# A change to a kernel

A Trainium2 kernel in Tile. Each change is traced through the code before it is run; then its result is given, and at the end why.

## The inputs

From the reference program:

~~~python
D_MODEL = 1024
BATCH = 1
SEQ = 1024
DEPTH = 1
DEC_BATCH = 1
DEC_SEQ = 64
PAST_LEN = 128
CHUNK = 64
PLE_DIM = 256
N_HEADS = 8
QK_NOPE = 64
QK_ROPE = 32
QK_DIM = QK_NOPE + QK_ROPE
V_DIM = 64
Q_LORA = 256
KV_LORA = 256
ROPE_THETA = 10000.0
ATTN_SCALE = QK_DIM ** -0.5
CONV_DIM = 512
CONV_W = 3
N_GROUPS = 4
EXPERTS_PER_GROUP = 8
N_EXPERTS = N_GROUPS * EXPERTS_PER_GROUP
TOP_K = 2
EXPERT_HIDDEN = 256
MOE_BLOCK = 128
Q_BLOCK = 128
EPS = 1e-6
IN_COLS = Q_LORA + KV_LORA + QK_ROPE + 3 * CONV_DIM + 2 * D_MODEL
kernel_name = "mla_shortconv_gated_hier_moe_stream_step"
_drawn_inputs = setup_inputs
def setup_inputs(seed: int = 0) -> dict:
    key = jax.random.key(seed)
    ks = jax.random.split(key, 32)
    L = DEPTH
    return {
        "x_prompt": _normal(ks[0], (BATCH, SEQ, D_MODEL), 1.0),
        "x_sample": _normal(ks[1], (DEC_BATCH, DEC_SEQ, D_MODEL), 1.0),
        "cache_kv_latent": _normal(ks[2], (L, DEC_BATCH, PAST_LEN, KV_LORA), 1.0),
        "cache_k_rope": _normal(ks[3], (L, DEC_BATCH, PAST_LEN, QK_ROPE), 1.0),
        "state_conv": _normal(ks[4], (L, DEC_BATCH, CONV_W - 1, CONV_DIM), 1.0),
        "p_prompt": _normal(ks[5], (L, BATCH, SEQ, PLE_DIM), 1.0),
        "p_sample": _normal(ks[6], (L, DEC_BATCH, DEC_SEQ, PLE_DIM), 1.0),
        "g_mix": _gain(ks[7], (L, D_MODEL)),
        "w_in": _normal(ks[8], (L, D_MODEL, IN_COLS), D_MODEL ** -0.5),
        "g_cq": _gain(ks[9], (L, Q_LORA)),
        "w_uq": _normal(ks[10], (L, Q_LORA, N_HEADS * QK_DIM), Q_LORA ** -0.5),
        "g_qn": _gain(ks[11], (L, QK_NOPE)),
        "g_qr": _gain(ks[12], (L, QK_ROPE)),
        "g_ckv": _gain(ks[13], (L, KV_LORA)),
        "w_ukv": _normal(ks[14], (L, KV_LORA, N_HEADS * (QK_NOPE + V_DIM)), KV_LORA ** -0.5),
        "g_kn": _gain(ks[15], (L, QK_NOPE)),
        "g_kr": _gain(ks[16], (L, QK_ROPE)),
        "w_oa": _normal(ks[17], (L, N_HEADS * V_DIM, D_MODEL), (N_HEADS * V_DIM) ** -0.5),
        "conv_w": _normal(ks[18], (L, CONV_W, CONV_DIM), CONV_W ** -0.5),
        "w_oc": _normal(ks[19], (L, CONV_DIM, D_MODEL), CONV_DIM ** -0.5),
        "w_o": _normal(ks[20], (L, D_MODEL, D_MODEL), D_MODEL ** -0.5),
        "g_ffn": _gain(ks[21], (L, D_MODEL)),
        "w_rg": _normal(ks[22], (L, D_MODEL, N_GROUPS), D_MODEL ** -0.5),
        "b_rg": _normal(ks[23], (L, N_GROUPS), 0.01),
        "w_re": _normal(ks[24], (L, D_MODEL, N_EXPERTS), D_MODEL ** -0.5),
        "b_re": _normal(ks[25], (L, N_EXPERTS), 0.01),
        "w1": _normal(ks[26], (L, N_EXPERTS, D_MODEL, EXPERT_HIDDEN), D_MODEL ** -0.5),
        "w3": _normal(ks[27], (L, N_EXPERTS, D_MODEL, EXPERT_HIDDEN), D_MODEL ** -0.5),
        "w2": _normal(ks[28], (L, N_EXPERTS, EXPERT_HIDDEN, D_MODEL), EXPERT_HIDDEN ** -0.5),
        "g_ple": _gain(ks[29], (L, D_MODEL)),
        "w_pg": _normal(ks[30], (L, D_MODEL, D_MODEL), D_MODEL ** -0.5),
        "w_ple": _normal(ks[31], (L, PLE_DIM, D_MODEL), PLE_DIM ** -0.5),
    }
def setup_inputs(seed=0):
    import zlib
    import numpy as np
    out = dict(_drawn_inputs(seed))
    spreads = {}
    factors = {'g_cq': 5.894,
     'g_qn': 7.779,
     'g_qr': 18.011,
     'g_kn': 5.203,
     'b_rg': 13.626,
     'g_ple': 7.122,
     'b_re': 3.454}
    for name, (base, spread) in spreads.items():
        noise = np.random.default_rng([zlib.crc32(name.encode()), seed]).standard_normal(out[name].shape)
        drawn = base * np.exp(spread * noise) if base else spread * noise
        out[name] = __import__('jax').numpy.asarray(drawn.astype(out[name].dtype))
    for name, factor in factors.items():
        out[name] = (out[name] * factor).astype(out[name].dtype)
    return out
~~~

## The kernel

This version passes the check below. Parts that the changes do not touch are left out, as marked.

~~~python
from contextlib import ExitStack
import concourse.bass as bass
import concourse.tile as tile
from concourse import mybir
from concourse._compat import with_exitstack
F32 = mybir.dt.float32
F32R = mybir.dt.float32r
BF16 = mybir.dt.bfloat16
I32 = mybir.dt.int32
AF = mybir.ActivationFunctionType
OP = mybir.AluOpType
AX = mybir.AxisListType
PSUM = bass.MemoryType.PSUM
T = 1088
NP = 1024
NS = 64
NT = 9
D = 1024
KD = 8
NH = 8
NK = 1216
NKP = 1280
EPS = 1e-6
SCALE = 96 ** -0.5
TB = 384
# ... lines 26 to 31 stand in the diff
NOROW = 2200.0
A2 = 2 * T
@with_exitstack
def body(ctx, tc, a):
    nc = tc.nc
    def pool(name, bufs=1, side=None, space=None):
# ... lines 38 to 43 left out
    def opened(*args, **kw):
        st = ExitStack()
        return st, st.enter_context(pool(*args, **kw))
    def hi(dst, src):
        nc.scalar.copy(dst, src)
    def lo(dst, src, h, eng=None):
        (eng or nc.vector).tensor_tensor(out=dst, in0=src, in1=h.bitcast(F32), op=OP.subtract)
    def mm3(ps, sh, sl, mh, ml, first, last):
        r = nc.tensor.matmul(ps, sh, mh, start=first, stop=False)
# ... lines 53 to 58 stand in the diff
        return raw
    def split(p, raw, shape, tag, bufs, eng=None):
        h = p.tile(shape, F32R, name=tag + "h", tag=tag + "h", bufs=bufs)
        l = p.tile(shape, F32R, name=tag + "l", tag=tag + "l", bufs=bufs)
        hi(h, raw)
        lo(l, raw, h[:], eng)
# ... lines 65 to 75 stand in the diff
    nc.gpsimd.memset(mhalf, -0.5)
    dram = ctx.enter_context(tc.tile_pool(name="dram", bufs=1, space=bass.MemoryType.DRAM))
    gscr = dram.tile([2, 8, 128, T], F32, name="gscr")
    qnd = [dram.tile([4, 128, n, 192], F32, name=f"qnd{n}{j}") for j, n in enumerate((4, 4, 1))]
    knd = [dram.tile([4, 128, n, 128], F32, name=f"knd{n}{j}") for j, n in enumerate((4, 4, 2))]
    ycd = dram.tile([8, 128, T - TB], F32, name="ycd")
    wsd = dram.tile([16, 2, 128, KD * 128], F32, name="wsd")
    vd = dram.tile([NH, 128, 10, 128], F32, name="vd")
    x1d = dram.tile([T, D], F32, name="x1d")
    h2d = dram.tile([T, D], F32, name="h2d")
    Yd = dram.tile([A2, D], F32, name="Yd")
    psA, pb = opened("pb", bufs=8, space=PSUM)
    def bank():
        return pb.tile([128, 512], F32, name="bk", tag="bk")
    hbs, hbp = opened("hTB")
    hB = [hbp.tile([128, KD, T - TB], F32R, name=f"hTB{n}") for n in "hl"]
    hs, hp = opened("hTA")
    hA = [hp.tile([128, KD, TB], F32R, name=f"hTA{n}") for n in "hl"]
# ... lines 94 to 99 left out
    zTh = zp.tile([128, 4, T], F32R, name="zTh")
    zTl = zp.tile([128, 4, T], F32R, name="zTl")
# ... lines 102 to 104 left out
    def g_load(g):
        wraw[g] = load(wp, [128, KD, 128], a["wing"][g], "w", 2)
    def g_split(g):
        wsp[g] = split(wp, wraw.pop(g), [128, KD, 128], "w", 2)
    def g_mm(ps, o, n, w, src, k0, k1, nk):
        xh, xl = src(o, n)
        r = [mm3(ps[:, :n], w[0][:, k], w[1][:, k], xh[:, k], xl[:, k], k == 0, k == nk - 1) for k in range(k0, k1)]
        return r[0]
    UW = T + 4
# ... lines 114 to 120 left out
    def ev_c(ct):
        csb = cp.tile([128, T], F32, name="csb", bufs=1)
# ... lines 123 to 161 left out
    xt_, hx_, rs_ = {}, {}, {}
    def A0(i):
        xt_[i] = load(xp, [128, D], a["x"][ROW0[i]:ROW0[i] + 128], "xt", 3)
    def A1(i):
        junk = xp.tile([128, D], F32, name="junk")
        ss = xp.tile([128, 1], F32, name="ss", bufs=3)
        nc.scalar.activation(junk, xt_[i], AF.Square, accum_out=ss)
        rs_[i] = xp.tile([128, 1], F32, name="rs", bufs=3)
# ... lines 170 to 188 left out
    def C(i):
        l0 = LO[i]
        c0 = ROW0[i] + l0
        n = 128 - l0
        for b in range(2):
            v = hb_[i][b].rearrange("p (j n) -> p j n", j=4)[:, :, l0:]
            xh, xl = hT(c0, n)
            hh = xh[:, 4 * b:4 * b + 4]
# ... lines 197 to 368 left out
    def L_stat(i):
        p1, p2 = st3[i]
        ss = lp.tile([128, 3], F32, name="ss3", bufs=2)
# ... lines 372 to 376 left out
        rs = lp.tile([128, 3], F32, name="rs3", bufs=2)
        rstd_c(rs, ss, cnorm[:, 16:19], 3)
        st3[i] += [rs, cq, ltk]
    def L_norm(i):
        p1, p2, rs, cq, ltk = st3[i]
        l0 = LO[i]
# ... lines 383 to 397 left out
        ps, ps2 = bank(), bank()
# ... lines 399 to 403 left out
    def L_ev(i):
        ps, ps2 = st3.pop(i)
        l0 = LO[i]
# ... lines 407 to 424 left out
    def q_a(i):
        xh, xl = cqT.pop(i)
        qn = hwp.tile([128, NH, 96], F32, name="qn")
        ss = hwp.tile([128, 16], F32, name="ssq")
# ... lines 429 to 436 left out
        rs = hwp.tile([128, 16], F32, name="rsq")
        rstd_c(rs, ss, cnorm[:, 0:16], 16)
        st4["q", i] = (ps2, rs, qn)
    def q_b(i):
        ps2, rs, qn = st4.pop(("q", i))
# ... lines 442 to 455 left out
    def kv_a(i):
# ... lines 457 to 465 left out
        ss = hwp.tile([128, 8], F32, name="ssk")
        nc.vector.tensor_reduce(out=ss, in_=kn, axis=AX.X, op=OP.add)
        rs = hwp.tile([128, 8], F32, name="rsk")
# ... lines 469 to 477 left out
    def kv_b(i):
        p, rs, kn = st4.pop(("k", i))
# ... lines 480 to 489 left out
    def fg_mm(j, c, k0):
# ... lines 491 to 496 left out
        first = g_mm(fps[j], o, n, fw[j], hT, k0, k0 + 2, KD)
        if pace:
            tc.add_manual_dep(first.ins, pace[-1].name,
# ... lines 500 to 598 left out
        ps = pT.tile([128, 512], F32, name="tp")
# ... lines 600 to 609 left out
        ps = pT.tile([128, 512], F32, name="tp")
# ... lines 611 to 620 left out
    UN = []
# ... lines 622 to 630 left out
    def u_S(u):
        h, i = UN[u]
        par = h % 2
        c0, nk, r0, _ = geo(i)
        nch = 1 if nk <= 512 else 2
        w = nk // nch
        ps = pS.tile([128, 2, 512], F32, name="S")
# ... lines 638 to 708 left out
    def u_out(h, po, c0, n):
# ... lines 710 to 714 left out
        nc.vector.tensor_tensor(out=aT[j][g, c0:c0 + n], in0=tmp[g, :n], in1=po[g, :n], op=OP.add)
# ... lines 716 to 723 left out
    for u in range(-3, NU + 1):
        if 0 <= u < NU:
            u_T(u)
        if u + 3 < NU:
            h3, i3 = UN[u + 3]
            first = u == -3 or UN[u + 2][0] != h3
            if first:
                while todo:
                    todo.pop(0)()
            u_S(u + 3)
            u_max(u + 3)
            if first and h3 + 1 < NH:
# ... lines 736 to 742 left out
        if todo and u >= 0:
            todo.pop(0)()
# ... lines 745 to 758 left out
    tab = ptab.tile([128, 64], F32, name="tab")
    fxs, fx = opened("flex")
    NHL, NY = 6, 3
# ... lines 762 to 768 stand in the diff
    wdma = []
    def w_dma(dst, src, eng=nc.sync):
        r = eng.dma_start(dst, src)
# ... lines 772 to 775 left out
        wdma.append(r.ins)
    def e_load(e, half=None, eng=nc.sync):
        for s in (0, 1) if half is None else (half,):
            t = slot(EP[e % len(EP)][s], [128, 3072], F32, "eraw")
            for j in range(3):
                w_dma(t[:, 1024 * j:1024 * j + 1024], a["we"][e, :, 3072 * s + 1024 * j:3072 * s + 1024 * j + 1024], eng)
            eraw[e, s] = t
    ys, yp = opened("ya", bufs=2)
    aTh, aTl = [], []
    for j in range(4):
        aTh.append(yp.tile([128, T], F32R, name=f"aTh{j}", bufs=1))
        aTl.append(yp.tile([128, T], F32R, name=f"aTl{j}", bufs=1))
    st6 = {}
    def y_load(d):
        st6["r", d] = load(yp, [128, 4, 128], a["woa"][:, d], "woa", 2)
        for s in range(2):
            st6["g", d, s] = load(yp, [128, T], gscr[s, d], "gm", 4)
    def y_split(d):
        st6["w", d] = split(yp, st6.pop(("r", d)), [128, 4, 128], "woa", 2)
    def y_ev(d, c, ps, o, n):
        mc, ga = st6["g", d, 0], st6["g", d, 1]
        g = ga[:, o:o + n]
# ... lines 798 to 804 stand in the diff
        for j in range(4):
            hi(aTh[j][:, o:o + n], aT[j][:, o:o + n])
            lo(aTl[j][:, o:o + n], aT[j][:, o:o + n], aTh[j][:, o:o + n])
    ats.close()
    lgp = ctx.enter_context(pool("lgp", side="right"))
    lg = lgp.tile([128, NT, 36], F32, name="lg")
    brt = lgp.tile([128, 36], F32, name="brt")
    gates = lgp.tile([128, 2, NT], F32, name="gates")
# ... lines 813 to 820 left out
    gplc = lgp.tile([128, KD], F32, name="gplc")
    M = lgp.tile([128, 2, NT, 32], BF16, name="M")
    rnk = lgp.tile([128, 2, NT], F32, name="rnk")
    slr = lgp.tile([128, 2, NT], F32, name="slr")
    mcf = lgp.tile([128, 32], BF16, name="mcf")
# ... lines 826 to 843 stand in the diff
        w = st6.pop(("w", d))
        for ci, (o, n) in enumerate(MCH):
            ps = bank()
            for k in range(4):
                mm3(ps[:, :n], w[0][:, k], w[1][:, k], aTh[k][:, o:o + n], aTl[k][:, o:o + n], k == 0, k == 3)
# ... lines 849 to 857 left out
            if ci == 2 and d == 4:
                nc.sync.dma_start(brt, a["gsm"][:, 576:612].to_broadcast([128, 36]))
# ... lines 860 to 865 left out
    fx2.append(fx2s.enter_context(pool("flex2")))
    xs2, xp2 = opened("xw")
    wbs, wbp = opened("woB")
# ... lines 869 to 875 stand in the diff
    wr = xp2.tile([128, KD, 36], F32, name="wrt")
    gcf = xp2.tile([128, KD], F32, name="gcf")
    nc.sync.dma_start(gffn, a["gbig"][1:2, :].to_broadcast([128, D]))
# ... lines 879 to 933 stand in the diff
    MCs, mss, prk = {0: None}, {}, {}
    def small(name, *sh, dt=F32, bufs=2):
        return xp2.tile([128] + list(sh), dt, name=name, bufs=bufs)
    def g4(x):
        return x[:, :, None].to_broadcast([128, 4, 8])
    ed = edesc[:, None, :].to_broadcast([128, 4, 8])
    def route1(i):
        gl = lg[:, i, 0:4]
        el = lg[:, i, 4:36].rearrange("p (g e) -> p g e", g=4)
        d1, d2, oh1, oh2, es2 = (small(n, 4, 8, bufs=1) for n in ("d1", "d2", "oh1", "oh2", "es2"))
        wg, wm = small("wg", 4), small("wm", 1)
        wm1, wm2 = small("wm1", 4), small("wm2", 4)
        V_.tensor_reduce(out=m1[:, i], in_=el, axis=AX.X, op=OP.max)
        V_.tensor_reduce(out=gm[:, i:i + 1], in_=gl, axis=AX.X, op=OP.max)
        V_.tensor_tensor(out=d1, in0=el, in1=g4(m1[:, i]), op=OP.is_ge)
        V_.scalar_tensor_tensor(out=wg, in0=gl, scalar=gm[:, i:i + 1], in1=gdesc, op0=OP.is_ge, op1=OP.mult)
        V_.tensor_tensor(out=d1, in0=d1, in1=ed, op=OP.mult)
        V_.tensor_reduce(out=wm, in_=wg, axis=AX.X, op=OP.max)
        V_.tensor_reduce(out=wm1, in_=d1, axis=AX.X, op=OP.max)
        V_.tensor_scalar(out=goh[:, i], in0=gdesc, scalar1=wm, scalar2=val[:, i:i + 1], op0=OP.is_equal, op1=OP.mult)
        V_.tensor_tensor(out=oh1, in0=ed, in1=g4(wm1), op=OP.is_equal)
        V_.scalar_tensor_tensor(out=es2, in0=oh1, scalar=-1e30, in1=el, op0=OP.mult, op1=OP.add)
        V_.tensor_tensor(out=M[:, 0, i].rearrange("p (g e) -> p g e", g=4), in0=oh1, in1=g4(goh[:, i]), op=OP.mult)
        V_.tensor_reduce(out=m2[:, i], in_=es2, axis=AX.X, op=OP.max)
        V_.tensor_tensor(out=d2, in0=es2, in1=g4(m2[:, i]), op=OP.is_ge)
        V_.tensor_tensor(out=d2, in0=d2, in1=ed, op=OP.mult)
        V_.tensor_reduce(out=wm2, in_=d2, axis=AX.X, op=OP.max)
        V_.tensor_tensor(out=oh2, in0=ed, in1=g4(wm2), op=OP.is_equal)
        V_.tensor_tensor(out=M[:, 1, i].rearrange("p (g e) -> p g e", g=4), in0=oh2, in1=g4(goh[:, i]), op=OP.mult)
        ms = small("ms", 32, dt=BF16)
        V_.tensor_tensor(out=ms, in0=M[:, 0, i], in1=M[:, 1, i], op=OP.add)
        mss[i] = ms
        mc = mcf if i == NT - 1 else small("mc", 32, dt=BF16, bufs=3)
        br = small("br", 2, 2, 32, dt=F32R, bufs=1)
        V_.tensor_tensor(out=br, in0=M[:, :, i, None, :].to_broadcast([128, 2, 2, 32]),
                         in1=tok4[:, :, :, i, None].to_broadcast([128, 2, 2, 32]), op=OP.mult)
        prk[i] = br
        if i == 0:
            V_.tensor_copy(mc, ms)
        else:
            V_.tensor_tensor(out=mc, in0=MCs[i], in1=ms, op=OP.add)
        MCs[i + 1] = mc
    def route2(i):
        ps = bank()
        if i:
            nc.tensor.matmul(ps[:, 0:32], oneb, MCs[i], start=True, stop=False)
        nc.tensor.matmul(ps[:, 0:32], trib, mss[i], start=i == 0, stop=True)
        pr = small("pr", 2, 32)
        V_.tensor_tensor(out=pr, in0=M[:, :, i], in1=ps[:, None, 0:32].to_broadcast([128, 2, 32]), op=OP.mult)
        V_.tensor_reduce(out=rnk[:, :, i], in_=pr, axis=AX.X, op=OP.add)
        am = small("am", 2, CAP, dt=F32R, bufs=1)
        for k in range(2):
            V_.tensor_scalar(out=am[:, k], in0=rid[:, 0:CAP], scalar1=rnk[:, k, i:i + 1], scalar2=None,
                             op0=OP.is_equal)
        prk[i] = (am, prk[i])
    def route3(i):
        am, br = prk.pop(i)
        for k in range(2):
            nc.tensor.matmul(tab[:CAP], am[:, k], br[:, k].rearrange("p s e -> p (s e)"), start=(i == 0 and k == 0),
                             stop=(i == NT - 1 and k == 1), skip_group_check=True)
# ... lines 994 to 1014 stand in the diff
    wpx = {}
    def e_hi(e, j):
        if e == NE and j >= NHL:
            for s in range(2):
                if s not in wpx:
                    wpx[s] = slot(SL["p"][s], [128, 3, 1024], F32R, "wpx")
# ... lines 1021 to 1025 left out
        raw = eraw[e, j // 3][:, 1024 * (j % 3):1024 * (j % 3) + 1024]
        if e == NE:
            nc.scalar.activation(h, raw, AF.Copy, scale=gplc[:, j:j + 1])
        else:
            hi(h, raw)
        wsl[e, j] = (h, l, raw)
    def e_lo(e, j, eng=None):
        h, l, raw = wsl[e, j]
        if e == NE:
            nc.vector.scalar_tensor_tensor(out=l, in0=raw, scalar=gplc[:, j:j + 1], in1=h.bitcast(F32), op0=OP.mult,
                                           op1=OP.subtract)
        else:
            lo(l, raw, h, eng)
        wsl[e, j] = (h, l)
# ... lines 1040 to 1058 stand in the diff
    xgs_, xgp = opened("xg")
    xT, ab, act, aT2, yy = {}, {}, {}, {}, {}
    xgs = [xgp.tile([128, D], F32, name=f"xg{j}", bufs=1) for j in range(3)]
    def gather(buf, col):
        nc.gpsimd.indirect_dma_start(out=buf, out_offset=None, in_=h2d[:, :],
                                     in_offset=bass.IndirectOffsetOnAxis(ap=col, axis=0),
                                     bounds_check=T - 1, oob_is_err=False)
    def x_tr(e, buf, b, p, n):
        xTh = p.tile([128, 4, n], F32R, name=f"xTh{b}", bufs=1)
        xTl = p.tile([128, 4, n], F32R, name=f"xTl{b}", bufs=1)
        ps = bank()
        for j in range(4):
            k = 4 * b + j
            nc.tensor.transpose(ps[:, 128 * j:128 * j + n], buf[:n, 128 * k:128 * k + 128], ident[:n, :n])
        v = ps.rearrange("p (j n) -> p j n", j=4)[:, :, 0:n]
        hi(xTh[:, :, 0:n], v)
        lo(xTl[:, :, 0:n], v, xTh[:, :, 0:n])
        xT[e, b] = (xTh, xTl)
    def w13_mm(e, k0, k1, n):
        if k0 == 0:
            ab[e] = bank()
        for k in range(k0, k1):
            h, l = xT[e, k // 4]
            wh, wl_ = wsl[e, k // 2]
            c = slice(512 * (k % 2), 512 * (k % 2) + 512)
            mm3(ab[e][:n], h[:, k % 4, 0:n], l[:, k % 4, 0:n], wh[:, c], wl_[:, c], k == 0, k == KD - 1)
    def act_(e, p, n):
        sa = p.tile([128, 256], F32, name="sa", bufs=1)
        ps = ab.pop(e)
# ... lines 1088 to 1090 left out
    def a_tr(e, p, n):
        ps = bank()
        sa = act.pop(e)
        for j in range(2):
            nc.tensor.transpose(ps[:, 128 * j:128 * j + n], sa[:n, 128 * j:128 * j + 128], ident[:n, :n])
# ... lines 1096 to 1098 left out
        hi(ath[:, :, 0:n], v)
        lo(atl[:, :, 0:n], v, ath[:, :, 0:n])
        aT2[e] = (ath, atl)
    def w2_mm(e, b, p, n):
        if b == 0:
            yy[e] = p.tile([128, D], F32, name="y", bufs=NY)
        h, l = aT2[e]
        c = slice(512 * b, 512 * b + 512)
        ps = bank()
        for k in range(2):
            wh, wl_ = wsl[e, 4 + k]
            mm3(ps[:n], h[:, k, 0:n], l[:, k, 0:n], wh[:, c], wl_[:, c], k == 0, k == 1)
        nc.scalar.copy(yy[e][:n, c], ps[:n])
    def scatter(buf, col):
        nc.gpsimd.indirect_dma_start(out=Yd[:, :], out_offset=bass.IndirectOffsetOnAxis(ap=col, axis=0), in_=buf,
                                     in_offset=None, bounds_check=A2 - 1, oob_is_err=False)
    for e in range(3):
        nc.gpsimd.memset(xgs[e], 0.0)
        gather(xgs[e][:CAP], idx[:CAP, 0, e:e + 1])
    e_load(4, eng=nc.gpsimd)
    e_load(5)
    for j in range(2, 6):
        e_lo(0, j)
    order.close()
    eps_, ep = opened("moe", bufs=2)
    x_tr(0, xgs[0], 0, ep, CAP)
    x_tr(0, xgs[0], 1, ep, CAP)
    scr, pos = ep.tile([128, D], F32, name="y", bufs=NY), [0]
# ... lines 1127 to 1135 left out
    def gate_values():
        gd = small2(NT, 4)
        V_.tensor_tensor(out=gd, in0=lg[:, :, 0:4], in1=gm[:, :, None].to_broadcast([128, NT, 4]), op=OP.subtract)
        nc.scalar.activation(gd, gd, AF.Exp)
        gs = small2(NT)
        V_.tensor_reduce(out=gs, in_=gd, axis=AX.X, op=OP.add)
        p2 = small2(NT)
        V_.tensor_tensor(out=m2, in0=m2, in1=m1, op=OP.subtract)
        V_.tensor_tensor(out=m2, in0=m2, in1=goh, op=OP.mult)
        V_.tensor_reduce(out=p2, in_=m2, axis=AX.X, op=OP.add)
        nc.scalar.activation(p2, p2, AF.Exp)
        V_.scalar_tensor_tensor(out=gs, in0=p2, scalar=1.0, in1=gs, op0=OP.add, op1=OP.mult)
        V_.reciprocal(gates[:, 0], gs)
        V_.tensor_tensor(out=gates[:, 1], in0=gates[:, 0], in1=p2, op=OP.mult)
    def overflow_counts():
        ps = bank()
        nc.tensor.matmul(ps[:, 0:32], oneb, MCs[NT], start=True, stop=True)
        cnt = small2(32)
        V_.tensor_scalar(out=cnt, in0=ps[:, 0:32], scalar1=float(127 - CAP), scalar2=None, op0=OP.add)
        ci = small2(32, dt=I32)
        V_.tensor_copy(ci, cnt)
        V_.tensor_scalar(out=ci, in0=ci, scalar1=7, scalar2=None, op0=OP.arith_shift_right)
# ... lines 1158 to 1161 left out
        V_.tensor_tensor_scan(out=inc, data0=cnt, data1=ov, initial=0.0, op0=OP.mult, op1=OP.add)
        exc = small2(32)
        V_.tensor_tensor(out=exc, in0=inc, in1=ov, op=OP.subtract)
        ove = small2(NOV, 32, dt=BF16)
        V_.tensor_tensor(out=ove[0:1], in0=inc[0:1, None, :].to_broadcast([1, NOV, 32]),
                         in1=ovn[0:1, :, None].to_broadcast([1, NOV, 32]), op=OP.is_le)
        ovf = small2(24)
        V_.memset(ovf[0:1], 0.0)
        V_.tensor_reduce(out=ovf[0:1, 1:NOV + 1], in_=ove[0:1], axis=AX.X, op=OP.add)
        V_.tensor_scalar(out=ovf[0:1], in0=ovf[0:1], scalar1=31.0, scalar2=None, op0=OP.min)
# ... lines 1172 to 1174 left out
        V_.tensor_tensor(out=pr, in0=M.rearrange("p k t e -> p (k t) e"),
                         in1=exc[:, None, :].to_broadcast([128, 2 * NT, 32]), op=OP.mult)
        V_.tensor_reduce(out=slr.rearrange("p k t -> p (k t)"), in_=pr, axis=AX.X, op=OP.add)
        V_.scalar_tensor_tensor(out=slr, in0=slr, scalar=128.0, in1=rnk, op0=OP.mult, op1=OP.add)
        V_.tensor_scalar(out=slr, in0=slr, scalar1=float(1 - CAP), scalar2=None, op0=OP.add)
        V_.scalar_tensor_tensor(out=slr, in0=rnk, scalar=float(CAP), in1=slr, op0=OP.is_ge, op1=OP.mult)
        V_.tensor_scalar(out=slr, in0=slr, scalar1=-1.0, scalar2=None, op0=OP.add)
    gate_values()
    overflow_counts()
    PL = {}
    SL = dict(r=(8, 9), h=(7, 1), l=(0, 2), o=(8, 9, 5), w=(4, 5, 6), p=(3, 4), x=(None, 6, 0, 7, 1, 2, None, 6, 0))
    def pl_load(j):
        n = (T, D)[j]
        t = slot(SL["r"][j], [128, 2, n], F32, "plr")
        for k in range(2):
            w_dma(t[:, k], a[("pT", "wple")[j]][:, k])
        PL["r", j] = t
    def pl_split(j, k):
        n = (T, D)[j]
        if k == 0:
            PL["h", j] = slot(SL["h"][j], [128, 2, n], F32R, "plh")
            PL["l", j] = slot(SL["l"][j], [128, 2, n], F32R, "pll")
        hi(PL["h", j][:, k], PL["r", j][:, k])
# ... lines 1198 to 1213 stand in the diff
        for k in range(n):
            w_dma(t[:, 1024 * k:1024 * k + 1024], a["wpg"][:, 3 * s + k])
        eraw[NE, s] = t
    def late(e):
        if e + 6 < NE:
            e_load(e + 6)
# ... lines 1220 to 1227 left out
    for e in range(NE):
# ... lines 1229 to 1232 left out
        def some(n):
            for _ in range(n):
                if sp:
                    x = sp.pop(0)
# ... lines 1237 to 1244 left out
        if e >= 1:
            w2_mm(e - 1, 0, ep, CAP)
            w2_mm(e - 1, 1, ep, CAP)
            scatter(yy.pop(e - 1)[:CAP], idx[:CAP, 1, e - 1:e])
# ... lines 1249 to 1276 left out
    with tc.For_i(0, nov, 1) as i:
        ev = nc.values_load(ovi[0:1, bass.ds(i + 1, 1)], engines=(mybir.EngineType.SP,), min_val=0, max_val=NE - 1,
                            skip_runtime_bounds_check_because="bounded by a minimum on the chip")
        xgo = op_.tile([128, D], F32, name="xgo", tag="xyo")
        nc.gpsimd.memset(xgo, 0.0)
        rb = op_.tile([128, 128], F32, name="rb")
        V_.tensor_scalar(out=rb, in0=rid, scalar1=bs, scalar2=None, op0=OP.add)
        V_.tensor_scalar(out=bs, in0=bs, scalar1=128.0, scalar2=None, op0=OP.add)
        ps = bank()
# ... lines 1286 to 1291 left out
        V_.tensor_scalar(out=gs, in0=ps[:, 0:2], scalar1=NOROW, scalar2=None, op0=OP.add)
# ... lines 1293 to 1295 left out
        ab["o"] = bank()
        for k in range(KD):
            r = load(op_, [128, 512],
                     a["we"][bass.ds(ev, 1), :, 512 * k:512 * k + 512].rearrange("o p n -> p (o n)"), "ov", 1)
            wh, wl_ = split(op_, r, [128, 512], "ovs", 1)
            h, l = xT["o", k // 4]
            mm3(ab["o"], h[:, k % 4], l[:, k % 4], wh, wl_, k == 0, k == KD - 1)
        act_("o", op_, 128)
        a_tr("o", op_, 128)
        yo = op_.tile([128, D], F32, name="yo", tag="xyo")
        h, l = aT2["o"]
        pso = [bank(), bank()]
        for j in range(2):
            for b in range(2):
                c = 4096 + 1024 * j + 512 * b
                r = load(op_, [128, 512], a["we"][bass.ds(ev, 1), :, c:c + 512].rearrange("o p n -> p (o n)"), "ov", 1)
                wh, wl_ = split(op_, r, [128, 512], "ovs", 1)
                mm3(pso[b], h[:, j], l[:, j], wh, wl_, j == 0, j == 1)
        for b in range(2):
            nc.scalar.copy(yo[:, 512 * b:512 * b + 512], pso[b])
        scatter(yo, gs[:, 1:2])
    ops_.close()
    XY = {}
# ... lines 1319 to 1373 stand in the diff
    for i in range(4, NT):
        ple(i)
        if i == 6:
            f_tr(0)
# ... lines 1378 to 1402 left out
def pack(inp):
# ... lines 1404 to 1408 left out
    kp = lambda m: np.ascontiguousarray(m.reshape(m.shape[0] // 128, 128, m.shape[1]).transpose(1, 0, 2))
    off = [0, 256, 512, 544, 1056, 1568, 2080, 3104, 4128]
    groups = []
    for ct in range(4):
        for s in (4, 5, 3):
            groups.append((off[s] + 128 * ct))
# ... lines 1415 to 1421 left out
    A["wo"] = kp(f("w_o")[0])
# ... lines 1423 to 1425 left out
    A["platT"] = kp(np.ascontiguousarray(f("cache_kv_latent")[0, 0].T))
    A["pkpeT"] = np.ascontiguousarray(f("cache_k_rope")[0, 0].T)
    cl = lambda m: np.ascontiguousarray(m.T.reshape(4, 128, m.shape[0]).transpose(1, 0, 2))
# ... lines 1429 to 1433 left out
    A["gffnT"] = np.ascontiguousarray(f("g_ffn")[0].reshape(8, 128).T)
    A["gpleT"] = np.ascontiguousarray(f("g_ple")[0].reshape(8, 128).T)
    A["wr"] = kp(np.concatenate([f("w_rg")[0], f("w_re")[0]], 1))
# ... lines 1437 to 1442 left out
    A["pT"] = kp(np.ascontiguousarray(p.T))
    inv = (1.0 / (np.float32(10000.0) ** (np.arange(0, 32, 2, dtype=np.float32) / np.float32(32)))).astype(np.float32)
    pos = np.concatenate([np.arange(1024), 128 + np.arange(64)]).astype(np.float32)
    ang = pos[:, None] * inv[None]
    cs = np.concatenate([np.cos(ang), np.sin(ang)], 1).astype(np.float32)
    A["rope"] = np.ascontiguousarray(np.stack([cs[r:r + 128] for r in ROW0], 1))
    A["ident"] = np.eye(128, dtype=np.float32)
# ... lines 1450 to 1456 left out
    qm = np.zeros((16, T), np.float32)
# ... lines 1458 to 1461 left out
    rc[0, 0:4] = 4 - np.arange(4)
    rc[0, 4:12] = 8 - np.arange(8)
    rc[0, 12:140] = np.arange(128)
    rc[0, 140:162] = np.arange(22)
# ... lines 1466 to 1473 stand in the diff
    A["rt"] = rt
    A["tri"] = np.triu(np.ones((128, 128), np.float32), 1)
    A["kmask"] = np.stack([km, 0 * km])
    A["qmask"] = np.stack([qm, 0 * qm])
    return A
OUTS = {"o_y": (T, D), "o_lat": (T, 288), "o_conv": (128, 4, 4)}
def kernel(**inputs):
# ... lines 1481 to 1486 left out
    for name, v in arrays.items():
        v = np.ascontiguousarray(v)
        feed[f"in_{name}_dram"] = v
        aps[name] = nc.dram_tensor(f"in_{name}_dram", v.shape, mybir.dt.from_np(v.dtype), kind="ExternalInput").ap()
    for name, shape in OUTS.items():
        aps[name] = nc.dram_tensor(f"{name}_dram", shape, F32, kind="ExternalOutput").ap()
# ... lines 1493 to 1499 left out
    return (cp(y[:NP], 1, NP, D), cp(y[NP:], 1, NS, D),
            cp(lat[:NP, :256], 1, 1, NP, 256), cp(lat[:NP, 256:], 1, 1, NP, 32), cp(conv[0:2], 1, 1, 2, 512),
            cp(lat[NP:, :256], 1, 1, NS, 256), cp(lat[NP:, 256:], 1, 1, NS, 32), cp(conv[2:4], 1, 1, 2, 512))
~~~

## The check

Each version is built for the chip and then run in the instruction-level simulator with its race detector on. The run must end, and the outputs must be finite and agree with the reference within bounds. A version can fail by a data race, a semaphore race, a deadlock, NaN or inf, wrong values, a read of memory that it has not written, or a refusal by the build. The simulator fills memory that was never written with NaN and refuses most reads of bytes that still belong to an earlier tile. Tile gives a tile its slot at its first write; tiles of one tag take their slots in the order in which the code first writes them, while other ready work may be reordered; a deadlock over slots is found when the kernel is built.

## Change 1, to the kernel above

~~~diff
--- before.py
+++ after.py
@@ -26,6 +26,7 @@
 CH = ((0, 384), (384, 384), (768, 320))
 ROW0 = [128 * i for i in range(8)] + [960]
 LO = [0] * 8 + [64]
+TN = [128] * 8 + [64]
 NE = 32
 CAP = 96
 NOV = 22
@@ -53,6 +54,9 @@
         nc.tensor.matmul(ps, sh, ml, start=False, stop=False)
         nc.tensor.matmul(ps, sl, mh, start=False, stop=last)
         return r
+    def mm2(ps, st, mh, ml, first, last):
+        nc.tensor.matmul(ps, st, mh, start=first, stop=False)
+        nc.tensor.matmul(ps, st, ml, start=False, stop=last)
     def load(p, shape, src, tag, bufs):
         raw = p.tile(shape, F32, name=tag + "_r", tag=tag + "_r", bufs=bufs)
         nc.sync.dma_start(raw, src)
@@ -65,11 +69,11 @@
         return h, l
     def rstd(out, ss, scale, n):
         nc.gpsimd.tensor_scalar(out=out, in0=ss, scalar1=scale, scalar2=EPS, op0=OP.mult, op1=OP.add)
-        nc.gpsimd.tensor_tensor(out=out, in0=out, in1=mhalf[:, :n], op=OP.pow)
+        nc.gpsimd.tensor_tensor(out=out, in0=out, in1=mhalf[:out.shape[0], :n], op=OP.pow)
     def rstd_c(out, ss, cvec, n):
         nc.gpsimd.tensor_tensor(out=out, in0=ss, in1=cvec, op=OP.mult)
         nc.gpsimd.tensor_scalar(out=out, in0=out, scalar1=1.0, scalar2=EPS, op0=OP.mult, op1=OP.add)
-        nc.gpsimd.tensor_tensor(out=out, in0=out, in1=mhalf[:, :n], op=OP.pow)
+        nc.gpsimd.tensor_tensor(out=out, in0=out, in1=mhalf[:out.shape[0], :n], op=OP.pow)
     keep = ctx.enter_context(pool("keep"))
     ident = keep.tile([128, 128], F32, name="ident")
     mhalf = keep.tile([128, 16], F32, name="mhalf")
@@ -762,7 +766,7 @@
     def slot(j, shape, dt, name):
         return (fx if j < 8 else fx2[0]).tile(shape, dt, name=name, tag=f"fx{j}", bufs=1)
     fx2 = []
-    EP = ((0, 1), (2, 3), (8, 9), (4, 5), (6, 7))
+    EP = ((0, 1), (2, 3), (8, 9), (6, 7), (4, 5))
     MCH = ((0, 384), (384, 384), (768, 320))
     mT = [[slot(2 * c + s, [128, KD, 384], F32R, f"mT{c}{s}") for s in range(2)] for c in range(3)]
     eraw, wsl = {}, {}
@@ -798,7 +802,11 @@
         nc.vector.tensor_tensor(out=g, in0=g, in1=ps[:, :n], op=OP.mult)
         nc.gpsimd.tensor_tensor(out=g, in0=g, in1=mc[:, o:o + n], op=OP.add)
         hi(mT[c][0][:, d, 0:n], g)
-        lo(mT[c][1][:, d, 0:n], g, mT[c][0][:, d, 0:n])
+        if c < 2:
+            lo(mT[c][1][:, d, 0:n], g, mT[c][0][:, d, 0:n])
+        else:
+            lo(mT[2][1][:, d, 0:256], g[:, 0:256], mT[2][0][:, d, 0:256])
+            lo(mT[2][0][:, d, 320:384], g[:, 256:320], mT[2][0][:, d, 256:320])
     y_load(0)
     y_split(0)
     for o, n in MCH:
@@ -826,18 +834,22 @@
     trib = lgp.tile([128, 128], BF16, name="trib")
     oneb = lgp.tile([128, 128], BF16, name="oneb")
     nc.vector.memset(oneb, 1.0)
+    nc.vector.memset(lg[:, NT - 1], 0.0)
     was, wap = opened("woA", side="right")
     wo = {}
-    wos = [slot(6 + j, [128, 3, D], F32R, "wos") for j in range(2)]
+    wos = [slot(6 + j, [128, 6, 512], F32R, "wos") for j in range(2)]
     def wo_get(k, p=None):
         raw = load(wap, [128, D], a["wo"][:, k], "wo", 1)
-        if 4 <= k < 7:
-            h, l = wos[(2 * k - 8) // 3][:, (2 * k - 8) % 3], wos[(2 * k - 7) // 3][:, (2 * k - 7) % 3]
-            hi(h, raw)
-            lo(l, raw, h)
-            wo[k] = (h, l)
-        else:
-            wo[k] = split(p or wap, raw, [128, D], f"wo{k}", 1)
+        wo[k] = []
+        for b in range(2):
+            v = raw[:, 512 * b:512 * b + 512]
+            if b == 0 and k < 6:
+                h, l = wos[k // 3][:, 2 * (k % 3)], wos[k // 3][:, 2 * (k % 3) + 1]
+                hi(h, v)
+                lo(l, v, h)
+                wo[k].append((h, l))
+            else:
+                wo[k].append(split(p or wap, v, [128, 512], f"wo{k}{b}", 1))
     y_load(1)
     pend = None
     for d in range(8):
@@ -869,7 +881,8 @@
     gffn = xp2.tile([128, D], F32, name="gffn")
     x1_, rs_, h2_, hb6, prt = {}, {}, {}, {}, {}
     def o_load(i):
-        x1_[i] = load(xp2, [128, D], a["x"][ROW0[i]:ROW0[i] + 128], "x1", 2)
+        x1_[i] = (wbp if i == 6 else xp2).tile([128, D], F32, name="x1", bufs=1 if i == 6 else 2)
+        nc.sync.dma_start(x1_[i][:TN[i]], a["x"][128 * i:128 * i + TN[i]])
     wo_get(7, wbp)
     o_load(0)
     o_load(1)
@@ -879,55 +892,79 @@
     nc.sync.dma_start(wr, a["wr"])
     nc.sync.dma_start(gcf, a["gffnT"])
     nc.vector.tensor_tensor(out=wr, in0=wr, in1=gcf[:, :, None].to_broadcast([128, KD, 36]), op=OP.mult)
+    wrs = xp2.tile([128, KD, 2, 36], F32R, name="wrs")
+    nc.vector.tensor_copy(wrs[:, :, 0], wr)
+    lo(wrs[:, :, 1], wr, wrs[:, :, 0])
+    id2 = xp2.tile([72, 36], F32, name="id2")
+    nc.vector.tensor_tensor(out=id2, in0=ident[0:72, 0:36], in1=ident[0:72, 36:72], op=OP.add)
     tri = xp2.tile([128, 128], F32, name="tri")
     nc.sync.dma_start(tri, a["tri"])
     nc.vector.tensor_copy(trib, tri)
     pso = {}
     def o_mm(i, b, fill):
         c = min(i // 3, 2)
-        r0 = ROW0[i] - MCH[c][0]
+        r0 = 128 * i - MCH[c][0]
         mh, ml = mT[c]
         ps = pso[i, b] = bank()
         for k in range(KD):
-            mm3(ps, mh[:, k, r0:r0 + 128], ml[:, k, r0:r0 + 128], wo[k][0][:, 512 * b:512 * b + 512],
-                wo[k][1][:, 512 * b:512 * b + 512], k == 0, k == KD - 1)
+            wh, wl = wo[k][b]
+            if i < 8:
+                mm3(ps, mh[:, k, r0:r0 + 128], ml[:, k, r0:r0 + 128], wh, wl, k == 0, k == KD - 1)
+            else:
+                mm2(ps, mh[:, k, r0:r0 + 128], wh, wl, k == 0, k == KD - 1)
             for f, *args in fill.get(k, ()):
                 f(*args)
     def o_add(i, b):
         ps = pso.pop((i, b))
         x1 = x1_[i]
         c = slice(512 * b, 512 * b + 512)
-        nc.vector.tensor_tensor(out=x1[:, c], in0=x1[:, c], in1=ps, op=OP.add)
+        n = TN[i]
+        for o in range(0, 128, n):
+            nc.vector.tensor_tensor(out=x1[:n, c], in0=x1[:n, c], in1=ps[o:o + n], op=OP.add)
     def o_sq(i):
         h2 = xp2.tile([128, D], F32, name="h2", bufs=1)
         ss = xp2.tile([128, 1], F32, name="ss4", bufs=2)
-        nc.scalar.activation(h2, x1_[i], AF.Square, accum_out=ss)
+        n = TN[i]
+        nc.scalar.activation(h2[:n], x1_[i][:n], AF.Square, accum_out=ss[:n])
         rs_[i] = xp2.tile([128, 1], F32, name="rs4", bufs=2)
-        rstd(rs_[i], ss, 1.0 / D, 1)
+        rstd(rs_[i][:n], ss[:n], 1.0 / D, 1)
         h2_[i] = h2
     def o_h2(i):
         x1, h2 = x1_[i], h2_.pop(i)
-        r0, l0 = ROW0[i], LO[i]
-        nc.vector.scalar_tensor_tensor(out=h2, in0=x1, scalar=rs_[i], in1=gffn, op0=OP.mult, op1=OP.mult)
-        nc.sync.dma_start(h2d[r0 + l0:r0 + 128], h2[l0:])
-        nc.sync.dma_start(x1d[r0 + l0:r0 + 128], x1[l0:])
+        r0, n = 128 * i, TN[i]
+        nc.vector.scalar_tensor_tensor(out=h2[:n], in0=x1[:n], scalar=rs_[i][:n], in1=gffn[:n], op0=OP.mult,
+                                       op1=OP.mult)
+        nc.sync.dma_start(h2d[r0:r0 + n], h2[:n])
+        nc.sync.dma_start(x1d[r0:r0 + n], x1[:n])
     def o_tr(i, b):
         if b == 0:
-            hb6[i] = xp2.tile([128, KD, 128], F32, name="h2T", bufs=1)
-        ps = bank()
+            hb6[i] = [xp2.tile([128, KD, 128], F32R, name=f"h2T{x}", bufs=1) for x in "hl"]
+        ps, n = bank(), TN[i]
         for j in range(4):
             k = 4 * b + j
-            nc.tensor.transpose(ps[:, 128 * j:128 * j + 128], x1_[i][:, 128 * k:128 * k + 128], ident)
-        nc.scalar.copy(hb6[i][:, 4 * b:4 * b + 4].rearrange("p j n -> p (j n)"), ps)
+            nc.tensor.transpose(ps[:, 128 * j:128 * j + n], x1_[i][:n, 128 * k:128 * k + 128], ident[:n, :n])
+        h, l = (x[:, 4 * b:4 * b + 4, 0:n] for x in hb6[i])
+        v = ps.rearrange("p (j n) -> p j n", j=4)[:, :, 0:n]
+        hi(h, v)
+        lo(l, v, h)
     def o_rt(i, k0, k1):
         if k0 == 0:
             prt[i] = bank()
-        ps = prt[i]
+        ps, n = prt[i], TN[i]
         for k in range(k0, k1):
-            nc.tensor.matmul(ps[:, 0:36], hb6[i][:, k], wr[:, k], start=k == 0, stop=k == KD - 1)
+            nc.tensor.matmul(ps[0:72, 0:n], wrs[:, k].rearrange("p s n -> p (s n)"), hb6[i][0][:, k, 0:n],
+                             start=k == 0, stop=False, skip_group_check=True)
+            nc.tensor.matmul(ps[0:36, 0:n], wrs[:, k, 0], hb6[i][1][:, k, 0:n], start=False, stop=k == KD - 1,
+                             skip_group_check=True)
         if k1 == KD:
-            nc.vector.scalar_tensor_tensor(out=lg[:, i], in0=prt.pop(i)[:, 0:36], scalar=rs_.pop(i), in1=brt,
-                                           op0=OP.mult, op1=OP.add)
+            lgT = xp2.tile([72, 128], F32, name="lgT")
+            nc.scalar.copy(lgT[:, 0:n], prt.pop(i)[0:72, 0:n])
+            prt[i] = lgT
+    def o_lg(i):
+        ps, n = bank(), TN[i]
+        nc.tensor.matmul(ps[:n, 0:36], prt.pop(i)[:, 0:n], id2, start=True, stop=True)
+        nc.vector.scalar_tensor_tensor(out=lg[:n, i], in0=ps[:n, 0:36], scalar=rs_.pop(i)[:n], in1=brt[:n],
+                                       op0=OP.mult, op1=OP.add)
     V_ = nc.vector
     gdesc, edesc, rid, ovn = c1[:, 0:4], c1[:, 4:12], c1[:, 12:140], c1[:, 140:140 + NOV]
     val, tok4 = c2[:, 0], c2[:, 1:5].rearrange("p (k s) t -> p k s t", k=2)
@@ -994,21 +1031,44 @@
     ET = mybir.EngineType
     order = ExitStack()
     order.enter_context(tc.manual_schedule(engines={ET.PE, ET.DVE, ET.Activation, ET.Pool, ET.SP}))
-    for i in range(NT):
+    for i in range(6):
         p = i - 1
         o_mm(i, 0, {} if i == 0 else {
-            **({0: [(route3, i - 2)]} if i >= 2 else {}), 1: [(o_tr, p, 1), (o_h2, p)], 4: [(o_rt, p, 0, 2)],
-            5: [(o_rt, p, 2, 4)], 6: [(o_rt, p, 4, 6)], 7: [(o_rt, p, 6, 8), (route1, p)]})
+            **({0: [(route3, i - 2)]} if i >= 2 else {}), 1: [(o_tr, p, 1), (o_h2, p)], 4: [(o_rt, p, 0, 4)],
+            5: [(o_rt, p, 4, 8)], 7: [(o_lg, p), (route1, p)]})
         o_add(i, 0)
-        if 1 <= i < NT - 1:
+        if 1 <= i:
             o_load(i + 1)
-        if i in (3, 6):
-            e_load(i // 3 - 1)
+        if i == 5:
+            o_load(7)
+        if i == 3:
+            e_load(0)
         if i == 1:
             e_load(2)
         o_mm(i, 1, {**({5: [(route2, p)]} if i >= 1 else {}), 6: [(o_tr, i, 0)]})
         o_add(i, 1)
         o_sq(i)
+    e_load(1)
+    o_mm(6, 0, {0: [(route3, 4)], 1: [(o_tr, 5, 1), (o_h2, 5)], 4: [(o_rt, 5, 0, 4)], 5: [(o_rt, 5, 4, 8)],
+                7: [(o_lg, 5), (route1, 5)]})
+    o_add(6, 0)
+    o_load(8)
+    o_mm(7, 0, {5: [(route2, 5)]})
+    o_add(7, 0)
+    o_mm(8, 0, {0: [(route3, 5)]})
+    o_add(8, 0)
+    e_load(3)
+    o_mm(6, 1, {0: [(o_tr, 6, 0)]})
+    o_add(6, 1)
+    o_sq(6)
+    o_mm(7, 1, {1: [(o_tr, 6, 1), (o_h2, 6)], 4: [(o_rt, 6, 0, 4)], 5: [(o_rt, 6, 4, 8)],
+                7: [(o_lg, 6), (route1, 6), (o_tr, 7, 0)]})
+    o_add(7, 1)
+    o_sq(7)
+    o_mm(8, 1, {1: [(o_tr, 7, 1), (o_h2, 7)], 3: [(o_rt, 7, 0, 4)], 4: [(o_rt, 7, 4, 8)],
+                5: [(o_lg, 7), (route2, 6), (route1, 7), (o_tr, 8, 0)]})
+    o_add(8, 1)
+    o_sq(8)
     wbs.close()
     was.close()
     whs, whp = opened("ewhl", side="right")
@@ -1040,19 +1100,20 @@
     def e_split(e, j):
         e_hi(e, j)
         e_lo(e, j)
-    e_load(3, 0)
     o_tr(NT - 1, 1)
     o_h2(NT - 1)
-    e_load(3, 1)
     e_hi(0, 0)
     e_lo(0, 0, nc.gpsimd)
     o_rt(NT - 1, 0, 8)
-    route3(NT - 2)
+    route3(NT - 3)
+    route2(NT - 2)
+    o_lg(NT - 1)
     route1(NT - 1)
     for j in range(1, 6):
         e_hi(0, j)
     e_lo(0, 1, nc.gpsimd)
     route2(NT - 1)
+    route3(NT - 2)
     route3(NT - 1)
     V_.tensor_scalar(out=idx[:CAP].rearrange("p s e -> p (s e)"), in0=tab[:CAP], scalar1=NOROW, scalar2=None, op0=OP.add)
     xs2.close()
@@ -1198,16 +1259,16 @@
         lo(PL["l", j][:, k], PL["r", j][:, k], PL["h", j][:, k])
     plo = {}
     def ple(i):
-        r0 = ROW0[i]
+        r0, n = 128 * i, TN[i]
         if i % 3 == 0:
             plo[i // 3] = slot(SL["o"][i // 3], [128, 3, D], F32, "plo")
         for b in range(2):
             ps = bank()
             c = slice(512 * b, 512 * b + 512)
             for k in range(2):
-                mm3(ps, PL["h", 0][:, k, r0:r0 + 128], PL["l", 0][:, k, r0:r0 + 128], PL["h", 1][:, k, c],
+                mm3(ps[:n], PL["h", 0][:, k, r0:r0 + n], PL["l", 0][:, k, r0:r0 + n], PL["h", 1][:, k, c],
                     PL["l", 1][:, k, c], k == 0, k == 1)
-            nc.scalar.copy(plo[i // 3][:, i % 3, c], ps)
+            nc.scalar.copy(plo[i // 3][:n, i % 3, c], ps[:n])
     def wpg_load(s):
         n = 3 if s < 2 else 2
         t = slot(SL["w"][s], [128, 1024 * n], F32, "eraw")
@@ -1319,55 +1380,65 @@
     def f_x(i, p=None):
         j = SL["x"][i]
         t = fp.tile([128, 3, D], F32, name="xy") if j is None else slot(j, [128, 3, D], F32, "xy")
-        r0 = ROW0[i]
-        nc.sync.dma_start(t[:, 0], x1d[r0:r0 + 128])
+        r0, n = 128 * i, TN[i]
+        nc.sync.dma_start(t[:n, 0], x1d[r0:r0 + n])
         XY[i] = t
     fs, fp = opened("tail", bufs=1)
     hT3 = [[fp.tile([128, KD, 128], F32R, name=f"hT3{n}") for n in "hl"],
                [wpx[1][:, x].rearrange("p (k n) -> p k n", k=KD) for x in (1, 2)]]
     F = {}
     def f_y(i):
-        r0 = ROW0[i]
+        r0, n = 128 * i, TN[i]
         for k in range(2):
-            nc.sync.dma_start(XY[i][:, 1 + k], Yd[T * k + r0:T * k + r0 + 128])
+            nc.sync.dma_start(XY[i][:n, 1 + k], Yd[T * k + r0:T * k + r0 + n])
     def f_comb(i):
-        xy = XY[i]
+        n = TN[i]
+        xy = XY[i][:n]
         x2 = xy[:, 0]
         for k in range(2):
-            nc.vector.scalar_tensor_tensor(out=x2, in0=xy[:, 1 + k], scalar=gates[:, k, i:i + 1], in1=x2,
+            nc.vector.scalar_tensor_tensor(out=x2, in0=xy[:, 1 + k], scalar=gates[:n, k, i:i + 1], in1=x2,
                                            op0=OP.mult, op1=OP.add)
-        ss = fp.tile([128, 1], F32, name="ss5", bufs=2)
+        ss = fp.tile([128, 1], F32, name="ss5", bufs=2)[:n]
         nc.scalar.activation(xy[:, 1], x2, AF.Square, accum_out=ss)
-        rs = fp.tile([128, 1], F32, name="rs5", bufs=4)
+        rs = fp.tile([128, 1], F32, name="rs5", bufs=4)[:n]
         rstd(rs, ss, 1.0 / D, 1)
         F[i] = [rs]
     def f_tr(i):
-        x2 = XY[i][:, 0]
+        n = TN[i]
+        x2 = XY[i][:n, 0]
         hh, hl = hT3[i % 2]
         for b in range(2):
             ps = bank()
             for j in range(4):
                 k = 4 * b + j
-                nc.tensor.transpose(ps[:, 128 * j:128 * j + 128], x2[:, 128 * k:128 * k + 128], ident)
-            v = ps.rearrange("p (j n) -> p j n", j=4)
-            hi(hh[:, 4 * b:4 * b + 4], v)
-            lo(hl[:, 4 * b:4 * b + 4], v, hh[:, 4 * b:4 * b + 4])
+                nc.tensor.transpose(ps[:, 128 * j:128 * j + n], x2[:, 128 * k:128 * k + 128], ident[:n, :n])
+            v = ps.rearrange("p (j n) -> p j n", j=4)[:, :, 0:n]
+            h = hh[:, 4 * b:4 * b + 4, 0:n]
+            hi(h, v)
+            lo(hl[:, 4 * b:4 * b + 4] if n == 128 else hh[:, 4 * b:4 * b + 4, n:], v, h)
         F[i] += [hh, hl]
     def f_mm(i, c0, n):
         rs, hh, hl = F[i]
-        x2 = XY[i][:, 0]
+        m = TN[i]
+        x2 = XY[i][:m, 0]
         c = slice(c0, c0 + n)
         ps = bank()[:, :n]
         for k in range(KD):
             wh, wl_ = wsl[NE, k]
-            mm3(ps, hh[:, k], hl[:, k], wh[:, c], wl_[:, c], k == 0, k == KD - 1)
-        sg = fp.tile([128, 512], F32, name="sg", bufs=2)[:, :n]
-        nc.scalar.activation(sg, ps, AF.Sigmoid, scale=rs)
-        nc.vector.tensor_tensor(out=sg, in0=sg, in1=plo[i // 3][:, i % 3, c], op=OP.mult)
+            if m == 128:
+                mm3(ps, hh[:, k], hl[:, k], wh[:, c], wl_[:, c], k == 0, k == KD - 1)
+            else:
+                mm2(ps, hh[:, k], wh[:, c], wl_[:, c], k == 0, k == KD - 1)
+        sg = fp.tile([128, 512], F32, name="sg", bufs=2)[:m, :n]
+        if m < 128:
+            nc.scalar.copy(sg, ps[m:])
+            nc.vector.tensor_tensor(out=sg, in0=sg, in1=ps[:m], op=OP.add)
+        nc.scalar.activation(sg, ps if m == 128 else sg, AF.Sigmoid, scale=rs)
+        nc.vector.tensor_tensor(out=sg, in0=sg, in1=plo[i // 3][:m, i % 3, c], op=OP.mult)
         nc.vector.tensor_tensor(out=x2[:, c], in0=sg, in1=x2[:, c], op=OP.add)
     def f_out(i, c=slice(0, D), eng=nc.gpsimd):
-        r0, l0 = ROW0[i], LO[i]
-        eng.dma_start(a["o_y"][r0 + l0:r0 + 128, c], XY[i][l0:, 0, c])
+        r0, n = 128 * i, TN[i]
+        eng.dma_start(a["o_y"][r0:r0 + n, c], XY[i][:n, 0, c])
     f_x(0), f_y(0)
     f_x(1), f_y(1)
     f_comb(0)
@@ -1466,8 +1537,8 @@
     A["rc"] = rc
     rt = np.zeros((128, 5, NT), np.float32)
     for i in range(NT):
-        t = ROW0[i] + np.arange(128)
-        v = np.arange(128) >= LO[i]
+        t = 128 * i + np.arange(128)
+        v = np.arange(128) < TN[i]
         rt[:, 0, i] = v
         for j, o in enumerate((0, 0, 0, T)):
             rt[:, 1 + j, i] = v * (t + o - NOROW)
~~~

### Trace

**Step 1. Inventory, in diff order.**
- Constants: `TN` gives eight tiles of 128 tokens and one of 64.
- Helpers: `mm2` is added. `rstd` and `rstd_c` slice `mhalf` by `out.shape[0]`.
- `EP`: the slot pairs (4,5) and (6,7) swap between experts 3 and 4 modulo 5.
- `y_ev`: chunk 2 puts the low part of tile 8 in columns 320:384 of `mT[2][0]`.
- `lg[:, 8]` is zeroed. `wos` is [128,6,512], and `wo_get` stores halves.
- `o_load`: tile 6 goes to `wbp`; the other tiles use tag `x1` in `xp2`, bufs 2.
- `wrs`, `id2` and `lgT` are added, and `hb6` becomes an F32R pair. `o_mm` runs `mm2` for tile 8, and `o_add`, `o_sq`, `o_h2`, `o_tr` and `o_rt` work on `TN[i]` rows. `o_lg` is added.
- The tile loop is cut to `range(6)`. Tiles 6, 7 and 8 run column half 0 first, then half 1, with new places for `route1`, `route2`, `route3` and the expert loads.
- The tail after `order` opens: `route3(6)`, `route2(7)`, `o_lg(8)`, `route1(8)`, `route2(8)`, `route3(7)`, `route3(8)`.
- `ple`, `f_x` to `f_out`, and `pack`'s `rt` move to 64 rows for tile 8.

**Step 2. Tile 8 packing.** `o_mm(8, b)` has c = 2 and r0 = 1024 − 768 = 256, so it reads columns 256:384 of `mT[2][0]`. `hi` writes columns 256:320 and the second `lo` writes 320:384, so all 128 are written. `mm2` leaves high products in rows 0–63 and low products in rows 64–127. `for o in range(0, 128, n)` adds both to `x1[:64]`. One DVE input is SBUF and the other PSUM, so no pair of SBUF inputs starts in different quadrants.

**Step 3. Router matmul.** The first matmul writes `ps[0:72]` with start at k = 0; the second adds into `ps[0:36]`. Could the unequal heights spoil accumulation? The Trainium skill's PSUM page says that start clears written-bits over the quadrants touched, and that a later matmul adds where the bit is set. Rows 0–71 lie in quadrants 0–2, and rows 0–35 lie inside them. The second matmul therefore adds. `id2` has ones at r = c and r = c + 36, so `o_lg` sums the two halves.

**Step 4. Weights and expert slots.** `wo_get` puts six half-0 pairs in 12 slices of 2 KiB, filling the two `wos` tiles. `wap` holds 6·4 + 8 = 32 KiB of splits, against 4·8 = 32 before. `e_load(3)` takes slots 6 and 7 after `o_mm(8, 0)`, the last half-0 reader. `e_load(1)` takes mT[1] after `o_mm(5, 1)`. Both release points precede the loads in code.

**Step 5. x1 and small tiles.** The `xp2` order is 0,1,2,3,4,5,7,8. `o_load(7)` needs tile 4, finished in `o_mm(5, 0)`'s fill. `o_load(8)` needs tile 5, finished in `o_mm(6, 0)`'s fill. `h2` and `hb6`, one buffer each, are rewritten only after `o_h2` and `o_rt` of the tile before. `rs4` with two buffers also keeps up.

**Step 6. Space.** `xp2` grows by 4096 (second `h2T`) + 2304 + 160 + 512 bytes, and `wbp` by 4096. Other pool sizes are left out, so no total can be formed.

**Step 7. One-buffer routing tiles, early trips.** `br = small("br", 2, 2, 32, dt=F32R, bufs=1)` is written in `route1(i)` and read by the PE in `route3(i)`. Thus `route3(i-1)` must be able to run before `route1(i)` writes `br`.
- At i = 2: `route3(0)` is at k = 0 and `route1(1)` at k = 7 of `o_mm(2, 0)`. Good.
- At i = 5: `route3(3)`, then `route1(4)`. Good.
- In `o_mm(6, 0)`: `route3(4)`, then `route1(5)`. Good.
- `route3(5)` is in `o_mm(8, 0)` and `route1(6)` in `o_mm(7, 1)`, which is emitted later. Good.

**Step 8. One-buffer routing tiles, last trips.** `o_mm(8, 1, {... 5: [(o_lg, 7), (route2, 6), (route1, 7), (o_tr, 8, 0)]})` writes `br` of tile 7 while `br` of tile 6 is unread. Its reader, `route3(NT - 3)`, comes only after `o_tr(NT - 1, 1)`, `o_h2(NT - 1)` and `o_rt(NT - 1, 0, 8)`. Can the PE reach `route3(6)` while the DVE waits?
- DVE order: `route1(7)` stops at `br`, waiting for `route3(6)`. Behind it stand the `lo` of `o_tr(8, 0)` and `o_add(8, 1)`.
- PE order: transposes of `o_tr(8, 0)`, the rest of `o_mm(8, 1)`, transposes of `o_tr(8, 1)`, `o_rt(8)`, then `route3(6)`.
- `o_tr(8, 1)` reads `x1_[8]` columns 512:1024, which `o_add(8, 1)` writes on the DVE. `o_rt(8)` also reads `h2Tl`, written by the blocked `lo`.

That closes a cycle: DVE `br` write → PE `route3(6)` → PE `o_tr(8, 1)` → DVE `o_add(8, 1)` → DVE `br` write.

**Step 9. Could the DVE step around it?** This region sits under `tc.manual_schedule(engines={ET.PE, ET.DVE, ET.Activation, ET.Pool, ET.SP})`, entered before the loop and closed by `order.close()` after the tail. Both DVE and PE are named, so their code order is taken as fixed. Free reordering of ready work would let `o_add(8, 1)` pass, but the name speaks against that. The old order had `route3(6)` at k = 0 of `o_mm(8, 0)`, before `route1(7)` at k = 7.

**Step 10. The tail's other inversions.** `route1(8)` writes `br` before `route3(7)`, and `route2(8)` writes the single `am` before it too. The PE's `route2(8)` needs `MCs[8]` from `route1(7)` and `mss[8]`, and the latter is written ahead of `br` in `route1(8)`. The PE could then go on to `route3(7)`. These two would resolve, unlike the one in step 8.

**Step 11. Final phase.** `f_tr(8)` fills `hT3[0]` columns 0:64 with the high part and 64: with the low part, and `f_mm` adds `ps[64:]` to `ps[:64]` before the sigmoid. Loads and stores use `[:n]`, so rows 64–127 are not read unwritten. Zeroed `lg` rows keep the gate arithmetic finite.

**Step 12. Weighing.** Packing, routing arithmetic and slot releases trace clean. The space sum stays open. The cycle of step 8 follows from `bufs=1` on `br` and the fixed order of two engines, on every schedule that keeps code order. The build is expected to report a deadlock over the slot of `br`.

Verdict before the run: it deadlocks (chance of passing: 10 in 100).

### Result

The version deadlocked.

~~~text
DeadlockException: Deadlock detected!
Tile br_9373 (needed by I-9374, InstTensorTensor from kernel.py::1005) is waiting for a slot of tag 'br' (without tag= or offset=, a tile's tag is its name) of pool 'xw' (bufs=1); all of that tag's slots are held by br_9271.
If the tiles on a line above must be live at the same time, raise bufs= for their tag or give some of them another tag.
  line 1564, in kernel: with tile.TileContext(nc, schedule_with_timeline_sim=True) as tc:
~~~

## Trying a fix

Step 8 found this cycle: br_9373, written at kernel.py::1005, is tile 7's br, and br_9271, holding the single xw slot, is tile 6's. The repair runs route3(6) before route1(7) without more space; step 10's milder inversion goes too, with route3(7) placed before route1(8).

~~~diff
--- before.py
+++ after.py
@@ -1066,6 +1066,6 @@
     o_add(7, 1)
     o_sq(7)
-    o_mm(8, 1, {1: [(o_tr, 7, 1), (o_h2, 7)], 3: [(o_rt, 7, 0, 4)], 4: [(o_rt, 7, 4, 8)],
-                5: [(o_lg, 7), (route2, 6), (route1, 7), (o_tr, 8, 0)]})
+    o_mm(8, 1, {1: [(o_tr, 7, 1), (o_h2, 7)], 3: [(route2, 6), (o_rt, 7, 0, 4)], 4: [(o_rt, 7, 4, 8)],
+                5: [(route3, 6), (o_lg, 7), (route1, 7), (o_tr, 8, 0)]})
     o_add(8, 1)
     o_sq(8)
@@ -1106,7 +1106,7 @@
     e_lo(0, 0, nc.gpsimd)
     o_rt(NT - 1, 0, 8)
-    route3(NT - 3)
     route2(NT - 2)
     o_lg(NT - 1)
+    route3(NT - 2)
     route1(NT - 1)
     for j in range(1, 6):
@@ -1114,5 +1114,4 @@
     e_lo(0, 1, nc.gpsimd)
     route2(NT - 1)
-    route3(NT - 2)
     route3(NT - 1)
     V_.tensor_scalar(out=idx[:CAP].rearrange("p s e -> p (s e)"), in0=tab[:CAP], scalar1=NOROW, scalar2=None, op0=OP.add)
~~~

Every br and am is now read by its route3 before the next write in code, and route3 still runs in tile order into tab. No pool grows. route2(6) at k = 3 needs only route1(6), emitted in o_mm(7, 1), and am freed by route3(5). What remains is what the deadlock may have hidden: the unprinted slot schedule behind the changed EP pairs, and the arithmetic of the new packing. A pass is more likely than not. Chance of passing: 77 in 100.

The patched version passed the check.

The run confirms that the patch cures the fault for the check; the patched version was not run on a chip. That `br_9271` and `br_9373` are tiles 6 and 7 is inferred from code order. "needs only `route1(6)`" is too narrow: `route2(6)` also reads `MCs[6]`, from `route1(5)`, which `route1(6)` reads too, so this adds no later wait. The patch gives up some distance between `route2(6)` and `route3(6)`. Moving `route3(7)` was not tested alone. `bufs=2` on `br`, 512 bytes more in each partition, was not tried.

## Why change 1 failed

The deciding rule comes from the message and the code: with one slot, the PE must be able to reach the last read of one trip's `br` without needing anything that the DVE has queued behind the next trip's write. Before the change the loop kept this for every tile, since `route3(i - 2)` at k = 0 preceded `route1(i - 1)` at k = 7 of the same `o_mm(i, 0)`, and the tail had `route3(NT - 2)` ahead of `route1(NT - 1)`.

On a chip. The build stops while the instructions are being ordered, so no program exists and nothing reaches a chip.

The trace in hindsight. The verdict before the run was right, by the real cause; step 8 decided it.

Step 9 rested on a guess: "their code order is taken as fixed". The result supports it, since a DVE free to run `o_add(8, 1)` and the `lo` calls of tile 8 first would have let the PE reach `route3(6)`.

Step 10 recounts correctly: `mss[8]` is written before `br` in `route1(8)`, so the PE can pass `route2(8)` to `route3(7)`. That was not run on its own, and the patched version no longer has that inversion.

Step 6's open space total rested on left-out pool sizes. The patched version adds no tile and passed, so the pools as the change left them fit.

To carry over. When a change moves software-pipelined stages under a manual order, list for each tag with a single buffer, as `br` here, the writer of trip i and the last reader of the tile that the code writes before it. Check that the reader's engine can reach that read without needing anything queued behind the blocked write.
